# A change to a kernel

A Trainium2 kernel in raw Bass. Each change is traced through the code before it is run; then its result is given, and at the end why.

## The inputs

From the reference program:

~~~python
D_MODEL = 1024
BATCH = 1
SEQ = 512
DEPTH = 2
GRID_W = 64
CTX_LEN = 256
N_MIXERS = 2
N_ATTN_LAYERS = (DEPTH + N_MIXERS - 1) // N_MIXERS
N_RET_LAYERS = DEPTH // N_MIXERS
HEAD_DIM = 64
N_HEADS = D_MODEL // HEAD_DIM
N_KV_HEADS = N_HEADS // 4
GQA_GROUP = N_HEADS // N_KV_HEADS
WINDOW = 128
ATTN_BLOCK = 128
ATTN_PROJ = (N_HEADS + 2 * N_KV_HEADS) * HEAD_DIM
RET_HEADS = D_MODEL // 256
RET_QK_DIM = D_MODEL // RET_HEADS
RET_V_DIM = 2 * D_MODEL // RET_HEADS
RET_VWIDTH = 2 * D_MODEL
RET_CHUNK = 128
RET_PROJ = 2 * D_MODEL + 2 * RET_VWIDTH
D_FF = -(-8 * D_MODEL // (3 * 256)) * 256
ROPE_BASE = 10000.0
EPS = 1e-6
NEG_INF = -1e30
N_GROUPS = 4
GROUP_W = D_MODEL // N_GROUPS
HEADS = 4
HEAD_DIM_2 = GROUP_W // HEADS
CHUNK = 128
DIFF_QK = HEAD_DIM_2 // 2
ROT_HALF = DIFF_QK // 2
ROPE_THETA = 10000.0
Q_BLOCK = 128
D_FF_2 = 2816
G_AU, G_AV, G_BX, G_BB, G_BC, G_CF, G_DQ, G_DK, G_DV = range(9)
IN_COLS = 9 * GROUP_W
KV_COL0 = G_DK * GROUP_W
def setup_inputs(seed=0):
    out = dict(first_inputs(seed))
    for name, value in second_inputs(seed + 1).items():
        if name != "x":
            out[name + "_2"] = value
    return out
def setup_inputs(seed=0):
    import zlib
    import numpy as np
    out = dict(_drawn_inputs(seed))
    spreads = {}
    factors = {'norm1_g': 6.986,
     'norm2_g': 5.839,
     'attn_q_norm': 8.0,
     'attn_k_norm': 8.0,
     'attn_sink': 8.0,
     'ret_gn_g': 8.0,
     'norm1_g_2': 5.331,
     'norm2_g_2': 26.606,
     'gmlp_bs_2': 64.0,
     'lambda_q1_2': 41.89,
     'lambda_k1_2': 5.937,
     'lambda_q2_2': 119.643,
     'lambda_k2_2': 8.0,
     'subln_g_2': 200.0,
     'final_g_2': 23.787,
     'gmlp_ws_2': 2.704}
    for name, (base, spread) in spreads.items():
        noise = np.random.default_rng([zlib.crc32(name.encode()), seed]).standard_normal(out[name].shape)
        drawn = base * np.exp(spread * noise) if base else spread * noise
        out[name] = jnp.asarray(drawn.astype(out[name].dtype))
    for name, factor in factors.items():
        out[name] = (out[name] * factor).astype(out[name].dtype)
    return out
~~~

## The kernel

This version passes the check below. Parts that the changes do not touch are left out, as marked.

~~~python
from contextlib import ExitStack
import concourse.bass as bass
from concourse import mybir
import numpy as np
ALU = mybir.AluOpType
ACT = mybir.ActivationFunctionType
F32 = mybir.dt.float32
F32R = mybir.dt.float32r
BF16 = mybir.dt.bfloat16
AX = mybir.AxisListType.X
P = 128
D = 1024
KT = D // P
S = 512
# ... lines 15 to 19 left out
LAST = [len(c) - 1 for c in CHUNKS]
HALVED = (0, 2)
TAIL_AT = 4
WIDE_DOWN = (0, 4, 4, 3)
EARLY = [(3, v) for v in range(16)]
MORE = ((), (2, 5), (2, 5))
H = 512
RING = 6
Q = 384
NV = 6 * D // P
NA = 6 * D // 512
A0 = 4
EPS = 1e-6
UNIT = KT * P
ALL = ((0, S, 0), (S, T, 1))
IMG = ((0, S, 0),)
U0 = -(S + P)
# ... lines 37 to 43 stand in the diff
        self.handles, self.n = {}, {}
    def handle(self, name):
        if name not in self.handles:
            self.handles[name] = self.ctx.enter_context(self.nc.semaphore(name))
            self.n[name] = 0
        return self.handles[name]
    def up(self, name, event, by=1):
        h = self.handle(name)
        self.n[name] += by
        self.values[name, event] = self.n[name]
        return h, by
# ... lines 55 to 60 stand in the diff
    return (3 if ch == 0 else 0) if l in HALVED else CHUNKS[l][ch]
def halves_order(l, ch):
    js = range(plain(l, ch), CHUNKS[l][ch])
    out = []
    for j in js:
        if j == js[0]:
            out += [(j, 1), (j, 2), (j, 6), (j, 7), (j, 5)]
        elif j < js[-1]:
            out += [(j, 1), (j - 1, 3), (j - 1, 4), (j, 6), (j, 7), (j, 2), (j, 5)]
        else:
            out += [(j, 1), (j - 1, 3), (j - 1, 4), (j, 6), (j, 7), (j, 5), (j, 2), (j, 4), (j, 3)]
    return out
def side(l, j, nj):
    return (nj - 1 - j) % 2 if l in HALVED else 0
def plan_units():
    units, first = [], {}
# ... lines 77 to 97 left out
        self.keys, self.place, self.before, self.pairs = [], {}, {}, []
# ... lines 99 to 144 left out
        self.before[key] = max(held)[1] if held else None
# ... lines 146 to 160 left out
class Memory:
    def __init__(self, nc, ctx, W):
# ... lines 163 to 165 left out
        self.X = t("X", [P, KT, T])
# ... lines 167 to 177 left out
        self.CAC = t("CAC", [P, 2, KT, 32])
        self.CIN = t("CIN", [P, 2, KT, 2])
# ... lines 180 to 182 left out
        self.ONE = t("ONE", [P, P])
        self.EPSC = t("EPSC", [P, 1])
        self.LG = t("LG", [P, 8])
        self.CW = t("CW", [P, 2, FT, 3])
        self.FG = t("FG", [P, KT])
        self.PS = [ctx.enter_context(nc.psum_tensor(f"PS{b}", [P, 1024], F32)) for b in range(4)]
        self.LT = [self.MOD[:, 3, 4 * i:4 * i + 4, :].rearrange("p a b -> p (a b)") for i in range(4)]
# ... lines 190 to 200 left out
    def tile(self, name, shape, dt=F32):
        n = 2 if dt == BF16 else 4
        for s in shape[1:]:
            n *= s
        out = self.nc.alloc_sbuf_tensor_at(name, shape, dt, offset=self.top)
# ... lines 206 to 221 left out
    def first_ada(self, stage):
        self.AR0 = []
        for i, at in enumerate(FIRST_ADA):
            self.top = stage + at
            self.AR0.append(self.tile(f"AR0{i}", [P, 4, 512]))
        self.top = stage + FIRST_ADA[1] + 4 * 2048
        self.EV0 = self.tile("EV0", [P, 512])
    def feed_forward(self):
        t, stage = self.tile, self.top
        self.WK = [t(f"WK{i}", [P, T]) for i in range(4)]
# ... lines 232 to 380 left out
def square_place(M, tag, k):
    return M.SQ4[k - 4] if tag == "1b" else M.WK[k % 2]
# ... lines 383 to 393 left out
    return M.NORM[tag in ("1a", "2a", "3a", "final")][:2]
# ... lines 395 to 398 left out
    return M.NORM[tag in ("1a", "2a", "3a", "final")][2][(KT * g + k) % 5][:, 0:b - a]
# ... lines 400 to 457 left out
                at["up", ch, j] = tiles
# ... lines 459 to 468 left out
def tensor_program(PE, M, on, FIRST):
    PS, HH, HL, WH, WL = M.PS, M.HH, M.HL, M.hi, M.lo
    def product(u, dst, src, nk, segs, after=None, ready=None, between=None):
# ... lines 472 to 474 left out
        hi, lo = src
# ... lines 476 to 509 left out
    def product_tail(u, src, nk, tag, after):
        hi, lo = src
# ... lines 512 to 522 left out
    def mean_part(tag, g, i):
        a, b, _ = groups(tag)[g]
        left = KT - alone(tag)
        PE.wait_ge(*(on("squared", (tag, alone(tag) + i - 1, g)) if i else on("square_summed", piece(tag, alone(tag) - 1, g))))
        t = square_place(M, tag, alone(tag) + i - 1)[:, a:b] if i else M.WK[2][:, a:b]
        mm = PE.matmul(mean_place(PS, tag)[:, a:b], M.ONE[:, :], t, start=(i == 0), stop=(i == left))
# ... lines 529 to 563 left out
                    mm.then_inc(*on.up("product", u + v))
    def product_rows(u, nk, k0, width, tiles, dst, first, last, ready=None, paired=False, event=None, between=None, done=True):
        PE.wait_ge(*on("w_lo", u))
        for at in range(nk * len(tiles)):
            if between:
                between(at)
            k, m = (at // len(tiles), tiles[at % len(tiles)]) if ready else (at % nk, tiles[at // nk])
            if ready and m == tiles[0]:
                PE.wait_ge(*on(ready[0], (*ready[1:], k0 + k)))
            for i, (h, w) in enumerate(((HH, WH), (HH, WL), (HL, WH))):
                mm = PE.matmul(dst(m), h[:, k0 + k, m * P:(m + 1) * P], w(u)[:, k * width:(k + 1) * width],
                               start=(first and k == 0 and i == 0 and not (paired and m % 2)),
                               stop=(last and k == nk - 1 and i == 2 and not (paired and m % 2 == 0)))
            if event and k == nk - 1 and event(m):
                mm.then_inc(*on.up(*event(m)))
        if done:
# ... lines 580 to 586 stand in the diff
                mm = PE.matmul(M.acc[32 * q:32 * q + 32, :], M.CAC[:, l // 2, 4 * half + q, :], buf[half][:, q, :],
                               start=(half == 0), stop=(half == 1))
            mm.then_inc(*on.up("ada_sum", (l, nb, half)))
    def ada_turn(l, nb, ev):
        PE.wait_ge(*on("ada_copied", (l, nb)))
        for s in range(4):
            c = FIRST_PARTS[nb] * 8 + 2 * s
            mm = PE.matmul(M.tr[:, c:c + 2], ev[:, s * P:(s + 1) * P], M.SEL[:, :],
                           start=True, stop=True)
        mm.then_inc(*on.up("ada_turned", (l, nb)))
    def before_part(l, nb):
        return (l, nb - 1) if nb else (l - 1, NA - 1) if l else None
    def first_mean_square():
# ... lines 600 to 609 stand in the diff
        if k == 2:
            ada_turn(0, 2, M.EV0)
            first_part(3)
        if k == 3:
            ada_turn(0, 3, M.EV0)
    def project(l, segs, between=None):
        u = FIRST["out", l]
        if l == 0:
            PE.wait_ge(*on("o_lo", (5, 1)))
        if l:
            product_pair(u, PS, segs, ("mix_lo", l), between)
        for n in range(2 * (l > 0), KT - 2):
            product(u + n, PS[n % 2], (HH, HL), KT, segs, ("x_out", (l, n - 2)) if n > 1 else None)
        product_tail(u + KT - 2, (HH, HL), KT, f"{l}b", [("x_out", (l, n)) for n in (KT - 4, KT - 3)])
    def halves(l, ch):
        up, nj, c0 = FIRST["up", l, ch], CHUNKS[l][ch], start(l, ch)
# ... lines 626 to 714 left out
    def context_mean(k):
        if k == 5:
            PE.wait_ge(*on("context_squared", 0))
            PE.matmul(mean_place(PS, "2a")[:, S:T], M.ONE[:, :], M.WK[2][:, S:T], start=True, stop=True).then_inc(
                *on.up("mean_square", ("2a", 0)))
    def attention():
        u = FIRST["qkv"]
        buf = (flat(M.aV, 0, 8).rearrange("p (a n) -> p a n", a=4), M.aAR)
# ... lines 723 to 728 left out
        def beside(p, at, squares_at, turn_at):
            if at == squares_at and p != 1:
                square_sum(p)
            if at == turn_at and p > 1:
                ada_turn(0, A0 + QK[p], M.aKF)
        product_pair(u, PS, ALL, ("h_lo", "0a", 0), beside_first)
        for p in range(2, 10):
# ... lines 736 to 740 left out
            ada_sum(0, A0 + QK[p], buf, (0, A0 + QK[p] - 1))
        for half in range(2):
# ... lines 743 to 746 left out
        for step in range(HEADS + LAG + 2):
# ... lines 748 to 871 left out
    def mixers(l):
# ... lines 873 to 946 left out
        for step in range(len(heads) + 3):
# ... lines 948 to 975 left out
            else:
                fourier(step - 6 * pace)
            j = step - 2
            if 0 <= j < len(heads):
                PE.wait_ge(*on("d_prob", (l, j)))
                PE.wait_ge(*(on("d_turned", (l, j - 1)) if j else on("dv_copied", (l, 1))))
                if j > 3 and j % 4 == 0:
                    PE.wait_ge(*on("d_out", (l, heads[j - 4][0])))
                for m in range(heads[j][2]):
                    mm = PE.transpose(PS[2][:, m * P:(m + 1) * P], M.dP[0][j % 3][:, m * P:(m + 1) * P], M.dID[:, :])
                mm.then_inc(*on.up("d_transposed", (l, j)))
        def square_sums(k):
            for t in range(2 if k == 2 else 0):
                PE.wait_ge(*on("o_squared", (l, t)))
                PE.wait_ge(*(on("mix_lo", (l, 5)) if t else on("d_out", (l, heads[-1][0]))))
                for a, b, _ in segs:
# ... lines 992 to 999 stand in the diff
    attention()
    project(0, ALL)
    feed_forward(0)
    retention()
    feed_forward(1)
    for l in (2, 3):
        project(l, segments(l), mixers(l))
        feed_forward(l)
    for i in range(2):
        mean_part("final", 1, i)
def scalar_program(AC, M, on, FIRST, W):
    PS, X, HH, MOD = M.PS, M.X, M.HH, M.MOD
    COPY, SQUARE, IDENT, EXP = ACT.Copy, ACT.Square, ACT.Identity, ACT.Exp
    def refill(place):
        for u in W.batch.get(place, ()):
            refill_one(u)
# ... lines 1016 to 1026 left out
    def ada_copy(l, nb, ev):
        AC.wait_ge(*on("ada_sum", (l, nb, 1)))
        if nb:
            AC.wait_ge(*on("ada_turned", (l, nb - 1)))
        AC.activation(ev, M.acc, COPY).then_inc(*on.up("ada_copied", (l, nb)))
    def rsqrt(tag, dst, var, tmp, ready):
        AC.wait_ge(*on(*ready))
        AC.activation(dst, var, ACT.Abs_reciprocal_sqrt, bias=M.EPSC[:, 0:1]).then_inc(*on.up("rsqrt", tag))
        AC.wait_ge(*on("rsqrt", tag))
        AC.activation(tmp, dst, SQUARE, scale=0.5 ** 0.5).then_inc(*on.up("rsqrt_half", tag))
    def square(tag, k, n):
        AC.activation(M.WK[k % 2][:, 0:n], X[:, k, 0:n], SQUARE).then_inc(*on.up("squared", (tag, k)))
# ... lines 1039 to 1043 left out
    def first_norm():
        for k in range(KT):
# ... lines 1046 to 1052 left out
            for a, b, j in ALL:
                i = AC.activation(t[:, a:b], t[:, a:b], IDENT, bias=MOD[:, 0, k, j:j + 1], scale=M.SCL[:, 0, 0, k, j:j + 1])
# ... lines 1055 to 1057 left out
    def tail_square(tag, k, g):
# ... lines 1059 to 1061 left out
        AC.activation(square_place(M, tag, k)[:, a:b], X[:, k, a:b], SQUARE).then_inc(*on.up("squared", (tag, k, g)))
# ... lines 1063 to 1140 left out
    def turned_high(l, n):
        AC.wait_ge(*on("t_raw", (l, n)))
        if n == 3:
            AC.wait_ge(*on("product", FIRST["up", l, 0] + 2 * plain(l, 0) - 1))
            dst, src = HH[:, 0:4, Q:T], M.TF[:, 4:8, 0:Q]
        else:
            dst, src = M.XH[:, n], M.X2[:, :, :] if n == 1 else M.XF[:, n]
        AC.activation(dst, src, COPY).then_inc(*on.up("t_hi", (l, n)))
    def halves(l, ch, ada):
        up, nj, c0 = FIRST["up", l, ch], CHUNKS[l][ch], start(l, ch)
# ... lines 1151 to 1154 left out
        def place(j):
            s = side(l, j, nj)
            return M.WK[2 * s], M.WK[2 * s + 1], half_banks(PS, s)
# ... lines 1158 to 1164 left out
        def silu(j, h):
            SG = place(j)[0][:, h * Q:h * Q + Q]
            AC.wait_ge(*on("joined", (l, c0 + j, 7 if h else 4)))
            AC.activation(SG, SG, ACT.Silu).then_inc(*on.up("gate_half", (l, c0 + j, h)))
# ... lines 1169 to 1172 left out
        def middle(j):
            AC.wait_ge(*on("joined", (l, c0 + j, 4)))
            AC.activation(PS[3][:, 0:T], place(j)[0][:, :], COPY, scale=M.CW[:, l - 2, c0 + j, 1:2]).then_inc(
                *on.up("conv_mid", (l, c0 + j)))
        def conv_silu(j):
            AC.wait_ge(*on("gate_taken_conv", (l, c0 + j)))
            AC.activation(place(j)[0][:, :], PS[3][:, 0:T], ACT.Silu).then_inc(*on.up("gate_silu", (l, c0 + j)))
# ... lines 1180 to 1182 left out
        for q, (_, _) in enumerate(order):
# ... lines 1184 to 1196 left out
            if ch == 0 and i == 1 and j == js[1]:
                AC.wait_ge(*on("cb_load", ada))
                AC.activation(M.CB[:, :, :], M.CB[:, :, :], ACT.Silu).then_inc(*on.up("cb", ada))
# ... lines 1200 to 1221 left out
    def feed_forward(l, ada, tag):
# ... lines 1223 to 1225 left out
        for ch, nj in enumerate(CHUNKS[l]):
            up, down, c0 = FIRST["up", l, ch], FIRST["down", l, ch], start(l, ch)
            for j in range(plain(l, ch)):
                jj, u, s = c0 + j, up + 2 * j, side(l, j, nj)
                SG, HF = M.WK[2 * s], M.WK[2 * s + 1]
# ... lines 1231 to 1237 left out
                if l < 2:
                    AC.activation(SG[:, 0:n], gate[:, 0:n], ACT.Silu).then_inc(*on.up("gate_taken", (l, jj)))
                else:
                    AC.activation(SG[:, 0:n], gate[:, 0:n], COPY, scale=M.CW[:, l - 2, jj, 1:2]).then_inc(*on.up("conv_mid", (l, jj)))
# ... lines 1242 to 1244 left out
                    AC.activation(SG[:, 0:n], SG[:, 0:n], ACT.Silu).then_inc(*on.up("gate_silu", (l, jj)))
                if jj == 0 and ada is not None and l not in HALVED:
                    AC.wait_ge(*on("cb_load", ada))
                    AC.activation(M.CB[:, :, :], M.CB[:, :, :], ACT.Silu).then_inc(*on.up("cb", ada))
# ... lines 1249 to 1257 left out
            if l in HALVED:
                halves(l, ch, ada)
# ... lines 1260 to 1270 left out
    def attention():
        u = FIRST["qkv"]
        def key_high(half):
            src = M.aQ[:, 6 + half, :]
            AC.wait_ge(*on("rope", 8 + half))
            AC.wait_ge(*on("rope_ctx", 8 + half))
            for g in range(2):
                own, other = slice(64 * g, 64 * g + 64), slice(64 - 64 * g, 128 - 64 * g)
                kg = M.aK[:, 2 * half + g, :, :]
                for i, (a, b) in enumerate(((0, L), (L, T))):
                    AC.activation(kg[own, 0, a:b], src[own, a:b], COPY).then_inc(*on.up("k_hi", (half, g, i)))
                    AC.activation(kg[other, 1, a:b], src[own, a:b], COPY).then_inc(*on.up("k_hi2", (half, g, i)))
        for p, n in enumerate(QK):
# ... lines 1284 to 1290 left out
            AC.activation(M.aSQ[:, :], PS[p % 2][:, 0:T], SQUARE).then_inc(*on.up("q_squared", n))
            refill(u + p + 2)
            if n < 8:
                ada_copy(0, A0 + n, M.aKF[:, 0:512])
# ... lines 1295 to 1298 left out
                AC.wait_ge(*on("k_hi2", (n - 6, 1, 1)))
            dst = M.aQ[:, n, S:T] if n < 8 else M.aQ[:, n - 2, 0:L]
            AC.activation(dst, raw[:, S:T], COPY).then_inc(*on.up("rope_ctx", n))
            if p in (3, 4):
                key_high(p - 3)
        def stack(b, g):
            own = slice(64 * g, 64 * g + 64)
            dst = M.aQS[b % 2][:].rearrange("p (t g) n -> p g t n", g=2)
            if b > 1:
                AC.wait_ge(*on("a_scores", 16 * b - 17))
            AC.activation(dst[own, g], M.aQ[own, :, b * P:(b + 1) * P], COPY).then_inc(*on.up("q_hi", (b, g)))
        AC.wait_ge(*on("rope", QK[-1]))
        for g in range(2):
            stack(0, g)
        for v in range(2):
            refill(u + 12 + v)
        for i in range(3):
# ... lines 1316 to 1321 stand in the diff
                w = len(keys(i // 16)) * P
                AC.wait_ge(*on("a_transposed", i))
                if i > 3:
                    AC.wait_ge(*on("a_values", (i - 4) // 2))
                AC.activation(M.aPT[i % 4][:, 0:w], PS[2][:, 0:w], COPY).then_inc(*on.up("a_turned", i))
            i = step
            if i < HEADS:
                b, n = i // 16, i % 16
                w = len(keys(b)) * P
                AC.wait_ge(*on("a_max", i))
                AC.wait_ge(*on("a_sink", i))
                AC.activation(M.aP[i % 4][:, 0:w + 1], M.aP[i % 4][:, 0:w + 1], EXP, bias=M.aNM[:, n:n + 1], scale=-1.0,
                              accum_out=M.aRSM[:, n:n + 1]).then_inc(*on.up("a_exp", i))
                if n in (4, 9) and b < 5:
                    stack(b + 1, n // 9)
            i = step - LAG - 3
# ... lines 1338 to 1343 left out
    def retention():
# ... lines 1345 to 1352 left out
        for h in range(4):
# ... lines 1354 to 1362 left out
            for e in range(2):
                refill(u + 6 + e)
                AC.wait_ge(*on("product", u + 4 + e))
                AC.activation(M.rG[:, e, :], bank(PS, 1 + 2 * e), ACT.Silu).then_inc(*on.up("r_gate", (h, e)))
            refill(u + 8)
            lf, lb = M.LG[:, h:h + 1], M.LG[:, h + 4:h + 5]
            AC.wait_ge(*on("r_dist", (h, 1)))
            AC.activation(M.rDC[:, :], M.rDC[:, :], EXP, scale=lf).then_inc(*on.up("r_decay_exp", (h, 0)))
            AC.activation(M.rTMP, M.rTMP, EXP, scale=lb).then_inc(*on.up("r_decay_exp", (h, 1)))
# ... lines 1372 to 1387 left out
            def gate(e):
                AC.wait_ge(*on("product", u + 8 + e))
                AC.activation(M.rG[:, e, :], bank(PS, 2 * e - 4), ACT.Silu).then_inc(*on.up("r_gate", (h, e)))
# ... lines 1391 to 1396 left out
            for e in range(4):
                AC.wait_ge(*on("r_values", (h, e)))
                AC.activation(M.rSQ[:, e, :], bank(PS, RS_BANKS[e]), SQUARE).then_inc(*on.up("r_squared", (h, e)))
# ... lines 1400 to 1426 left out
    def mixers(l):
# ... lines 1428 to 1438 left out
        for q, t in enumerate((T1, T2)):
            mm = nt // 2
            AC.activation(t[:, 0:mm * L], flat(M.AV, q * mm, (q + 1) * mm), SQUARE).then_inc(*on.up("av_squared", (l, q)))
# ... lines 1442 to 1447 left out
        for p in range(ROWS_AT):
# ... lines 1449 to 1451 left out
            if p == 5:
                AC.wait_ge(*on("lambda_dots", l))
                AC.activation(M.LAM[:, 0:2], M.LAM[:, 0:2], EXP).then_inc(*on.up("lambda_exp", l))
# ... lines 1455 to 1459 left out
        def middle(v):
            AC.wait_ge(*on("conv_product", (l, v)))
            AC.activation(T2[:, 0:n], T1[:, 0:n], COPY, scale=M.SW[:, v, 1:2]).then_inc(*on.up("sconv_mid", (l, v)))
# ... lines 1463 to 1491 left out
        for step in range(len(heads) + 3):
# ... lines 1493 to 1507 left out
            if j < len(heads):
                w = heads[j][2] * P
                for mp in range(2):
                    p = M.dP[mp][j % (3 - mp)][:, 0:w]
                    AC.wait_ge(*on("d_max", (l, j, mp)))
                    AC.activation(p, p, EXP, bias=M.dNM[:, j % 4, mp:mp + 1], scale=-1.0,
                                  accum_out=M.dRL[:, j % 4, mp:mp + 1]).then_inc(*on.up("d_exp", (l, j, mp)))
            if step < 6 * pace and step % pace == pace - 1:
                z_copy(ROWS_AT + step // pace)
            if step in (2 * pace + 1, 5 * pace + 1):
                middle(step // (3 * pace))
            if step >= 6 * pace:
                fourier(step - 6 * pace)
        N = [*M.dP[0], M.dP[1][0]]
        AC.wait_ge(*on("d_out", (l, heads[-1][0])))
        for t in range(2):
            AC.activation(N[t][:, 0:n], M.OD[:, t, 0:n], SQUARE).then_inc(*on.up("o_squared", (l, t)))
        for t in range(2):
            rsqrt(("o", l, t), N[2 + t][:, 0:n], PS[2 + t][:, 0:n], N[t][:, 0:n], ("o_square_sum", (l, t)))
# ... lines 1527 to 1543 stand in the diff
    refill(1)
    ada_copy(0, 1, M.EV0[:, :])
    first_norm()
    attention()
    project(0, "0b", T)
    norm("0b", 0, 1, lambda v, g: ("x_out", (0, KT - 2 + v, g)), FIRST["up", 0, 0])
    feed_forward(0, 1, "1a")
    norm("1a", 1, 0, lambda v, g: ("x_down", (0, LAST[0], KT - 2 + v, g)), FIRST["ret"])
    retention()
    norm("1b", 1, 1, lambda v, g: ("r_out", (3, 2 + v, g)), FIRST["up", 1, 0])
    feed_forward(1, 2, "2a")
    norm_image(FIRST["zin", 2])
    for l in (2, 3):
        n = segments(l)[-1][1]
        mixers(l)
        AC.wait_ge(*on("mix_lo", (l, 7)))
        project(l, f"{l}b", n)
# ... lines 1561 to 1565 left out
def vector_program(VE, M, on, FIRST, W):
    PS, X, HH, HL, MOD, SCL = M.PS, M.X, M.HH, M.HL, M.MOD, M.SCL
# ... lines 1568 to 1573 left out
    def step(ins, event):
        ins.then_inc(*on.up("step", event))
        VE.wait_ge(*on("step", event))
# ... lines 1577 to 1584 left out
        for which in range(2):
# ... lines 1586 to 1602 left out
    def ada_bias(l):
        VE.wait_ge(*on("ada_taken", ada_order(l - 1)[-1]))
        for j in range(2):
            n = NV if j in ada_columns(l, NV - 1) else 2 * KT
            i = VE.tensor_tensor(MOD[:, l, 0:n, j], MOD[:, l, 0:n, j], M.ADB[:, l, 0:n], ALU.add)
        step(i, ("mod", l, 0))
        scales(l, 0, 0, NV)
    def newton(tag, dst, var, tmp):
        VE.wait_ge(*on("rsqrt_half", tag))
        step(VE.scalar_tensor_tensor(tmp, var, EPS, tmp, ALU.add, ALU.mult), ("newton", tag))
        VE.scalar_tensor_tensor(dst, tmp, 1.5, dst, ALU.subtract, ALU.mult, reverse0=True).then_inc(*on.up("rms", tag))
        VE.wait_ge(*on("rms", tag))
    def first_norm():
        newton("0a", M.RI[:, 0:T], PS[2][:, 0:T], M.RS[:, 0:T])
        def scaled(k):
            if k > 4:
# ... lines 1619 to 1624 stand in the diff
                for j in range(2):
                    i = VE.tensor_tensor(MOD[:, 0, v:v + 4, j], tr[:, v:v + 4, j], M.ADB[:, 0, v:v + 4], ALU.add)
            step(i, ("mod", 0, ("first", k0)))
            for j in range(2):
                i = VE.scalar_tensor_tensor(SCL[:, 0, 0, k0:k0 + 4, j], MOD[:, 0, KT + k0:KT + k0 + 4, j], 1.0,
                                            M.GN[:, 0, 0, k0:k0 + 4], ALU.add, ALU.mult)
            step(i, ("scl", 0, ("first", k0)))
        def low(k):
            VE.wait_ge(*on("h_hi", ("0a", 0, k)))
            VE.tensor_tensor(HL[:, k, :], M.TT[k % 5][:, :], HH[:, k, :].bitcast(F32),
                             ALU.subtract).then_inc(*on.up("h_lo", ("0a", 0, k)))
        scaled(0)
        scaled(1)
        refill(0)
        refill(1)
        finish(0)
# ... lines 1641 to 1653 left out
    def scaled(tag, l, which, g, k):
# ... lines 1655 to 1659 left out
        VE.scalar_tensor_tensor(scaled_tile(M, tag, g, k), X[:, k, a:b], SCL[:, l, which, k, j:j + 1], RI[:, a:b],
# ... lines 1661 to 1729 left out
    def last_norm():
        def scale(g, tiles):
            a, b, _ = groups("final")[g]
            for k in tiles:
                VE.scalar_tensor_tensor(X[:, k, a:b], X[:, k, a:b], M.FG[:, k:k + 1], norm_tiles(M, "final")[0][:, a:b], ALU.mult,
# ... lines 1735 to 1739 left out
        scale(0, range(4))
        update(0, 1)
        scale(0, range(4, KT))
        update(1, 1)
        root("final", 1)
        scale(1, range(KT))
    def down(l, ch, m, segs, src):
        VE.wait_ge(*on("product", FIRST["down", l, ch] + m))
        for a, b, j in segs:
            i = VE.scalar_tensor_tensor(X[:, m, a:b], src[:, a:b], MOD[:, l, 40 + m, j:j + 1], X[:, m, a:b], ALU.mult, ALU.add)
        i.then_inc(*on.up("x_down", (l, ch, m)))
    def down_tail(l, tag):
        def update(v, g):
# ... lines 1753 to 1755 left out
            VE.scalar_tensor_tensor(X[:, m, a:b], tail_place(PS, tag, v, g), MOD[:, l, 40 + m, j:j + 1], X[:, m, a:b],
                                    ALU.mult, ALU.add).then_inc(*on.up("x_down", (l, LAST[l], m, g)))
        return update
    def out_tail(l):
        def update(v, g):
# ... lines 1761 to 1763 left out
            VE.scalar_tensor_tensor(X[:, n, a:b], tail_place(PS, f"{l}b", v, g), MOD[:, l, 16 + n, j:j + 1], X[:, n, a:b],
                                    ALU.mult, ALU.add).then_inc(*on.up("x_out", (l, n, g)))
        return update
    def retention_tail(v, g):
        a, b, _ = groups("1b")[g]
        VE.wait_ge(*(on("product", FIRST["ret"] + 62 + v) if g else on("tail", ("1b", v))))
        for e in range(2):
            f = 4 + 2 * v + e
            i = VE.scalar_tensor_tensor(X[:, f, a:b], PS[v][:, 512 * g + L * e:512 * g + L * e + L], MOD[:, 1, 16 + f, 0:1],
                                        X[:, f, a:b], ALU.mult, ALU.add)
        i.then_inc(*on.up("r_out", (3, 2 + v, g)))
    def project(l, segs):
        u = FIRST["out", l]
        for n in range(KT - 2):
            VE.wait_ge(*on("product", u + n))
            for a, b, j in segs:
                i = VE.scalar_tensor_tensor(X[:, n, a:b], PS[n % 2][:, a:b], MOD[:, l, 16 + n, j:j + 1], X[:, n, a:b],
# ... lines 1781 to 1786 stand in the diff
        dst, a, b = ((M.XF[:, 0], M.TF[:, 0:4, Q:T], M.TF[:, 0:4, 0:Q]), (M.X2[:, :, :], M.TF[:, 4:8, Q:T], M.XF[:, 0]),
                     (M.XF[:, 2], M.TF[:, 4:8, Q:T], M.TF[:, 0:4, Q:T]),
                     (M.TF[:, 4:8, 0:Q], M.TF[:, 4:8, 0:Q], M.X2[:, :, :]))[n]
        if n in (1, 3):
            VE.wait_ge(*on("t_raw", (l, n // 2)))
        VE.tensor_tensor(dst, a, b, ALU.subtract).then_inc(*on.up("t_raw", (l, n)))
    def turned_low(l, n):
        VE.wait_ge(*on("t_hi", (l, n)))
        if n == 3:
            dst, src, hi = HL[:, 0:4, Q:T], M.TF[:, 4:8, 0:Q], HH[:, 0:4, Q:T]
        else:
            dst, src, hi = M.XL[:, n], M.X2[:, :, :] if n == 1 else M.XF[:, n], M.XH[:, n]
        VE.tensor_tensor(dst, src, hi.bitcast(F32), ALU.subtract).then_inc(*on.up("t_lo", (l, n)))
    def weight_sum(u, i):
        up, gate, SF, before = M.WR[u % 3], M.WR[(u + 1) % 3], M.SF, W.pair_before[u]
        if before is not None and i != 7:
# ... lines 1803 to 1814 left out
    def halves(l, ch, ada):
        up, nj, c0 = FIRST["up", l, ch], CHUNKS[l][ch], start(l, ch)
# ... lines 1817 to 1821 left out
        def place(j):
            s = side(l, j, nj)
            return M.WK[2 * s], M.WK[2 * s + 1], half_banks(PS, s)
# ... lines 1825 to 1865 left out
        for q in range(len(order)):
# ... lines 1867 to 1906 left out
            if i == 1 and ("up", ch, j) in slots:
                if ch == 0:
                    VE.wait_ge(*on("cb", ada))
                ada_tiles(l, slots["up", ch, j])
# ... lines 1911 to 1922 left out
    def feed_forward(l, ada):
        segs = segments(l)
        n = segs[-1][1]
        slots = ada_slots(l) if ada is not None else {}
        for ch, nj in enumerate(CHUNKS[l]):
            up, first, c0 = FIRST["up", l, ch], FIRST["down", l, ch], start(l, ch)
            for j in range(plain(l, ch)):
                jj, u, s = c0 + j, up + 2 * j, side(l, j, nj)
                SG, HF = M.WK[2 * s], M.WK[2 * s + 1]
# ... lines 1932 to 1946 left out
                if ada is not None and l not in HALVED:
                    if jj == 0:
                        VE.wait_ge(*on("cb", ada))
                    ada_tiles(l, slots["up", ch, j][:1])
# ... lines 1951 to 1972 left out
                if ada is not None and l not in HALVED:
                    ada_tiles(l, slots["up", ch, j][1:])
            if l in HALVED:
                halves(l, ch, ada)
            for m in range(KT if ch < LAST[l] else KT - 1 if l == 1 else KT - 2):
# ... lines 1978 to 1991 left out
                if ada is not None:
                    ada_tiles(l, slots.get(("down", ch, m), ()))
                if ada is not None and ch == LAST[l] and m == 0:
                    ada_bias(ada)
    def attention():
        u = FIRST["qkv"]
        VE.wait_ge(*on("table", "attention"))
        def key_low(half):
            src = M.aQ[:, 6 + half, :]
            for g in range(2):
                own, other = slice(64 * g, 64 * g + 64), slice(64 - 64 * g, 128 - 64 * g)
                kg = M.aK[:, 2 * half + g, :, :]
                for i, (a, b) in enumerate(((0, L), (L, T))):
                    hi = kg[own, 0, a:b].bitcast(F32)
                    VE.wait_ge(*on("k_hi", (half, g, i)))
                    VE.tensor_tensor(kg[own, 1, a:b], src[own, a:b], hi, ALU.subtract)
                    VE.tensor_tensor(kg[other, 0, a:b], src[own, a:b], hi, ALU.subtract).then_inc(*on.up("k_lo", (half, g, i)))
# ... lines 2009 to 2020 left out
            if n in (6, 7):
                VE.wait_ge(*on("k_hi2", (n - 6, 1, 1)))
                VE.wait_ge(*on("k_lo", (n - 6, 1, 1)))
            dst = M.aQ[:, n, 0:S] if n < 8 else M.aQ[:, n - 2, L:T]
            VE.tensor_tensor(dst, raw[:, 0:S], M.aT2[:, :], ALU.add).then_inc(*on.up("rope", n))
            if p in (3, 4):
                key_low(p - 3)
        def stack(b, g):
            own, other = slice(64 * g, 64 * g + 64), slice(64 - 64 * g, 128 - 64 * g)
            dst = M.aQS[b % 2][:].rearrange("p (t g) n -> p g t n", g=2)
            VE.wait_ge(*on("q_hi", (b, g)))
            VE.tensor_tensor(dst[other, g], M.aQ[own, :, b * P:(b + 1) * P], dst[own, g].bitcast(F32),
                             ALU.subtract).then_inc(*on.up("q_stacked", (b, g)))
        VE.wait_ge(*on("rope", QK[-1]))
        for g in range(2):
            stack(0, g)
        ada_finish(0, 2, 4 * A0, NV)
# ... lines 2038 to 2043 stand in the diff
        VE.wait_ge(*on("aSK", 0))
        for at in range(HEADS + LAG + 5):
            i = at
            if i < HEADS:
                b, n = i // 16, i % 16
                w = len(keys(b)) * P
                VE.wait_ge(*on("a_scores", i))
                m0 = P if b == 0 or b > 3 else 0
                if i > 3:
                    VE.wait_ge(*on("a_transposed", i - 4))
                VE.tensor_tensor_reduce(M.aP[i % 4][:, 0:w], PS[n % 2][:, 0:w], M.aMK[:, m0:m0 + w], -0.125,
                                        M.aSK[:, n:n + 1], ALU.add, ALU.min, M.aNM[:, n:n + 1]).then_inc(*on.up("a_max", i))
            i = at - 1
            if 0 <= i < HEADS:
                b, n = i // 16, i % 16
                w = len(keys(b)) * P
                VE.wait_ge(*on("a_exp", i))
# ... lines 2061 to 2073 left out
    def retention():
# ... lines 2075 to 2096 left out
        for h in range(4):
# ... lines 2098 to 2189 left out
            for n in range(4 if h < 3 else 2):
                half = n % 2
                VE.wait_ge(*on("product", o + n))
                for v in range(2):
                    f = 2 * n + v
                    i = VE.scalar_tensor_tensor(X[:, f, 0:S], PS[half][:, 512 * v:512 * v + 512], MOD[:, 1, 16 + f, 0:1],
                                                X[:, f, 0:S], ALU.mult, ALU.add)
                i.then_inc(*on.up("r_out", (h, n)))
                refill(o + 2 + n)
    def mixers(l):
# ... lines 2200 to 2225 left out
            VE.tensor_scalar(LAM[:, 2:3], LAM[:, 2:3], lam0, -1.0, ALU.add, ALU.mult).then_inc(*on.up("step", ("lambda", l, 2)))
            VE.tensor_scalar(M.SLG[:, :], M.SLG[:, :], 1.0 - lam0, None, ALU.mult).then_inc(*on.up("step", ("subln", l)))
# ... lines 2228 to 2281 left out
        def low(k, a, b, src, event):
            VE.wait_ge(*on("mix_hi", event))
            VE.tensor_tensor(HL[:, k, a:b], src, HH[:, k, a:b].bitcast(F32), ALU.subtract).then_inc(*on.up("mix_lo", event))
# ... lines 2285 to 2315 left out
                step(VE.reciprocal(sums, sums), ("d_sum", l, j))
                VE.tensor_tensor(sums[:, 1:2], sums[:, 1:2], LAM[:, 2:3], ALU.mult)
                step(VE.tensor_scalar(p0[:, 0:w], p0[:, 0:w], sums[:, 0:1], None, ALU.mult), ("d_first", l, j))
                VE.scalar_tensor_tensor(p0[:, 0:w], p1[:, 0:w], sums[:, 1:2], p0[:, 0:w], ALU.mult,
                                        ALU.add).then_inc(*on.up("d_prob", (l, j)))
            if 0 < at <= 6 * pace and at % pace == 0:
                refill(u + mix_place(ROWS_AT + at // pace - 1) + 2)
            for v in range(2):
                if at in (pace * (3 * v + 2), pace * (3 * v + 2) + 2):
                    conv(v, (at - pace * (3 * v + 2)) // 2)
                if at == pace * (3 * v + 3):
                    conv(v, 2)
            fourier(at - 6 * pace)
        N = [*M.dP[0], M.dP[1][0]]
        for t in range(2):
            newton(("o", l, t), N[2 + t][:, 0:n], PS[2 + t][:, 0:n], N[t][:, 0:n])
            VE.scalar_tensor_tensor(M.OD[:, t, 0:n], M.OD[:, t, 0:n], M.SLG[:, 0:1], N[2 + t][:, 0:n],
# ... lines 2333 to 2343 stand in the diff
        step(VE.tensor_tensor(s1, s1, z, ALU.mult), "log2")
        step(VE.tensor_tensor(s2, s1, s1, ALU.mult), "log3")
        step(VE.tensor_scalar(series, s2, 1.0 / 17, 1.0 / 15, ALU.mult, ALU.add), "log4")
        for n in (13, 11, 9, 7, 5, 3, 1):
            step(VE.tensor_tensor(series, series, s2, ALU.mult), ("log5", n))
            step(VE.tensor_scalar(series, series, 1.0 / n, None, ALU.add), ("log6", n))
        step(VE.tensor_tensor(series, series, s1, ALU.mult), "log7")
        step(VE.tensor_scalar(LG, LG, 0.0, None, ALU.min), "log8")
        step(VE.scalar_tensor_tensor(LG, series, -2.0, LG, ALU.mult, ALU.add), "log9")
# ... lines 2353 to 2360 stand in the diff
    norm("0b", 0, 1, out_tail(0), FIRST["up", 0, 0])
    feed_forward(0, 1)
    norm("1a", 1, 0, down_tail(0, "1a"), FIRST["ret"])
    retention()
    norm("1b", 1, 1, retention_tail, FIRST["up", 1, 0])
    feed_forward(1, 2)
    norm_image(FIRST["zin", 2])
    for l in (2, 3):
        mixers(l)
        project(l, segments(l))
        norm(f"{l}b", l, 1, out_tail(l), FIRST["up", l, 0])
        feed_forward(l, 3 if l == 2 else None)
        if l == 2:
            norm("3a", 3, 0, down_tail(2, "3a"), FIRST["zin", 3])
    last_norm()
def pool_program(PO, M, on, dram):
    X, WK = M.X, M.WK
    def squares(tag, n):
        PO.memset(WK[2][:, 0:n], 0.0).then_inc(*on.up("square_summed", (tag, -1)))
# ... lines 2380 to 2383 left out
        for event, a, b, k in pieces:
            PO.wait_ge(*on("squared", event))
            PO.wait_ge(*on("square_summed", done))
            PO.tensor_tensor(WK[2][:, a:b], WK[2][:, a:b], WK[k % 2][:, a:b], ALU.add).then_inc(*on.up("square_summed", event))
            done = event
    def modulation(f, n):
        order = ada_order(f)
        if n == 0:
            PO.dma_start(flat(M.CB, 0, 2), dram["cb"][min((f + 1) // 2, 1)]).then_inc(*on.up("cb_load", f + 1, 16))
        if n > 1:
            PO.wait_ge(*on("ada_taken", order[n - 2]))
        l, v = order[n]
        PO.dma_start(M.AT[n % 2][:, :], dram["adat"][l - 1, v]).then_inc(*on.up(f"mod_load{n % 2}", (l, v), 16))
    def feed_forward(l):
        PO.wait_ge(*(on("t_lo", (l, 3)) if l in HALVED else on("h_lo", (f"{l}b", 1, KT - 1))))
        for n in range(len(ada_order(l))):
            modulation(l, n)
    def context_square(k):
        SUM = WK[2][:, S:T]
        if k == 0:
            PO.wait_ge(*on("x_load", 1))
            PO.tensor_tensor(SUM, X[:, 0, S:T], X[:, 0, S:T], ALU.mult).then_inc(*on.up("context_step", 0))
            return
        t = WK[k % 2][:, S:T]
        if k > 2:
            PO.wait_ge(*on("context_step", (k - 2, 1)))
        PO.tensor_tensor(t, X[:, k, S:T], X[:, k, S:T], ALU.mult).then_inc(*on.up("context_step", (k, 0)))
        PO.wait_ge(*on("context_step", (k, 0)))
        i = PO.tensor_tensor(SUM, SUM, t, ALU.add)
        i.then_inc(*(on.up("context_step", (k, 1)) if k < KT - 1 else on.up("context_squared", 0)))
    def attention():
        PO.wait_ge(*on("aSK", 0))
        for i in range(HEADS):
            w, n = len(keys(i // 16)) * P, i % 16
            if i > 3:
                PO.wait_ge(*on("a_transposed", i - 4))
            PO.tensor_copy(M.aP[i % 4][:, w:w + 1], M.aSK[:, n:n + 1]).then_inc(*on.up("a_sink", i))
    for t, name in ((M.CIN, "cin"), (M.SEL, "sel"), (M.LG, "decay"), (M.ADB, "adb"), (M.GN, "gn"), (M.FG, "finalg"), (M.CW, "ffnconv")):
# ... lines 2422 to 2428 stand in the diff
    feed_forward(0)
    PO.wait_ge(*on("d_lo", (0, LAST[0], CHUNKS[0][-1] - 1)))
    squares("1a", T)
    PO.wait_ge(*on("y_lo", (3, 3)))
    squares("1b", S)
    for n in range(len(ada_order(1))):
        modulation(1, n)
        if 8 <= n < 16:
            context_square(n - 8)
    PO.wait_ge(*on("d_lo", (1, LAST[1], CHUNKS[1][-1] - 1)))
    squares("2a", S)
    for l in (2, 3):
        segs = segments(l)
        PO.wait_ge(*on("mix_lo", (l, 7)))
        squares(f"{l}b", segs[-1][1])
        if l == 2:
            feed_forward(2)
        PO.wait_ge(*on("d_lo", (l, LAST[l], CHUNKS[l][-1] - 1)))
        squares("3a" if l == 2 else "final", segs[-1][1])
def sync_program(SP, M, on, FIRST, W, dram, out):
    def load(u):
        if u >= len(W.units):
            return
        tensor, i, n = W.units[u]
        if u > 2:
            for use in W.last_uses(u - 3):
                SP.wait_ge(*on(*use))
        SP.dma_start(M.WR[u % 3][:, 0:n], dram[tensor][i]).then_inc(*on.up(f"load{u % 3}", u, 16))
    def ada(l, nb, half, buf, after=None):
# ... lines 2458 to 2464 stand in the diff
    def feed_forward(l):
        for ch in range(len(CHUNKS[l])):
            for u in range(FIRST["up", l, ch], FIRST["down", l, ch] + KT):
                load(u + 3)
    xt = dram["xt"].rearrange("p (k t) -> p k t", k=KT)
    for q in range(4):
        SP.dma_start(M.X[:, 2 * q:2 * q + 2, :], xt[:, 2 * q:2 * q + 2, :]).then_inc(*on.up(f"x_load{q}", 0, 16))
# ... lines 2472 to 2479 stand in the diff
                        (M.aQG[:, :], dram["qkgain"])))
    u = FIRST["qkv"]
    buf = (M.aV[:, :, :].rearrange("p (a b) n -> p a (b n)", b=2), M.aAR[:, :, :])
    for n in range(12):
        part = {0: 0}.get(n, n - 2 if 2 < n < 10 else None)
        if part is not None:
            for half in range(2):
                ada(0, A0 + part, half, buf, (0, A0 + part - 1))
        if n == 0:
            load(2)
        load(u + n + 3)
    SP.wait_ge(*on("rope", QK[-1]))
    SP.wait_ge(*on("rope_ctx", QK[-1]))
    SP.wait_ge(*on("ada_sum", (0, NA - 1, 1)))
    for t, src in ((M.aSK[:, :], dram["sink"]), (M.aMK[:, 0:P], dram["mask"][:, 3 * P:4 * P]),
                   (M.aMK[:, 4 * P:5 * P], dram["mask"][:, 5 * P:6 * P])):
        SP.dma_start(t, src).then_inc(*on.up("mask", 0, 16))
# ... lines 2497 to 2503 left out
    for h in range(4):
        for n in range(16):
            if n == 2:
# ... lines 2507 to 2512 left out
                if h == 1:
                    SP.wait_ge(*on("h_lo", ("1a", 1, KT - 1)))
                    SP.dma_start(M.X[:, :, S:T], dram["xc2"].rearrange("p (k t) -> p k t", k=KT)).then_inc(*on.up("x_load", 1, 16))
# ... lines 2516 to 2545 left out
    for g, (a, b, _) in enumerate(groups("final")):
        for k in range(KT):
            SP.wait_ge(*on("final", (k, g)))
            SP.dma_start(out[k][:, a:b], M.X[:, k, a:b]).then_inc(*on.up("stored", 0, 16))
# ... lines 2550 to 2552 left out
    half = dim // 4
# ... lines 2554 to 2559 left out
def layout(x):
    f = np.float32
    a = {k: np.asarray(v) for k, v in x.items()}
    def cols(v):
        v = v.reshape(*v.shape[:-1], -1, P)
# ... lines 2565 to 2568 left out
    cin = np.stack([np.stack([a["c"][0], a["c_ctx"]], 0), np.stack([a["c_2"][0], a["c_ctx_2"]], 0)], 0)
    d["cin"] = cin.reshape(2, 2, KT, P).transpose(3, 0, 2, 1).reshape(P, -1)
# ... lines 2571 to 2574 left out
    sel = np.zeros((P, 2), f)
    for q in range(4):
        for j in range(2):
            sel[32 * q + j, j] = 1
    d["sel"] = sel
    w = np.concatenate([a["ada_w"], a["w_ada_2"]], 0)
    d["ada"] = w[0].reshape(2, 4, P, 12, 512).transpose(3, 0, 2, 1, 4)[FIRST_PARTS].reshape(24, P, 4, 512)
# ... lines 2582 to 2584 left out
    def units(w, kt):
        n = w.shape[1] // P
# ... lines 2587 to 2677 left out
def kernel(**inputs):
# ... lines 2679 to 2681 left out
    nc = program({k: v.shape for k, v in arrays.items()},
# ... lines 2683 to 2686 left out
~~~

## The check

Each version is built for the chip and then run in the instruction-level simulator with its race detector on. The run must end, and the outputs must be finite and agree with the reference within bounds. A version can fail by a data race, a semaphore race, a deadlock, NaN or inf, wrong values, a read of memory that it has not written, or a refusal by the build. The simulator fills memory that was never written with NaN and refuses most reads of bytes that still belong to an earlier tile. The race detector takes semaphore waits and drains, with what follows from them, as order. Queue order serves between TensorE's matmuls and transposes, except in the row-tile case below; on another engine it does not order a compute instruction's write after an earlier compute instruction's read, whatever the distance. It also counts as data races, when nothing orders them, two engines on one PSUM bank and 32-partition quadrant, reads included; two matmuls from different row tiles of one tiling mode into one bank and quadrant; and two Pool instructions in which different Q7 cores both read or both write the same 16 partitions, the cores being counted from each operand's start partition. A wait on an engine's compute instruction covers its earlier compute instructions. Most reads of SBUF or PSUM bytes last written under another tensor's name are refused, padding included.

## Change 1, to the kernel above

~~~diff
--- before.py
+++ after.py
@@ -37,7 +37,7 @@
 NU = L + S - U0
 NB = 5 * P + 1
 FIRST_PARTS = [0, 2, 1, *range(3, NA)]
-FIRST_ADA = (30720, 38912, 63488, 87584)
+FIRST_ADA = (30720, 38912, 49152, 57344, 65536, 73728, 87584, 95776)
 class Signals:
     def __init__(self, nc, ctx, values, final):
         self.nc, self.ctx, self.values, self.final = nc, ctx, values, final
@@ -55,6 +55,8 @@
     def __call__(self, name, event):
         v = self.values[name, event] if self.final else self.values.get((name, event), 1)
         return self.handle(name), v
+def ada_slot(nb, half):
+    return 2 * (nb if nb < A0 else nb % 2) + half
 def start(l, ch):
     return sum(CHUNKS[l][:ch])
 def plain(l, ch):
@@ -580,7 +582,7 @@
             mm.then_inc(*on.up("product", u))
     def ada_sum(l, nb, buf, before):
         for half in range(2):
-            PE.wait_ge(*on(f"ada_load{2 * (nb % 2) + half}", (l, nb)))
+            PE.wait_ge(*on(f"ada_load{ada_slot(nb, half)}", (l, nb)))
             if half == 0 and before is not None:
                 PE.wait_ge(*on("ada_copied", before))
             for q in range(4):
@@ -600,10 +602,10 @@
         for k in range(KT):
             PE.wait_ge(*on("squared", ("0a", k)))
             for a, b, _ in ALL:
-                mm = PE.matmul(PS[2][:, a:b], M.ONE[:, :], M.WK[k % 3][:, a:b], start=(k == 0), stop=(k == KT - 1))
+                mm = PE.matmul(PS[2][:, a:b], M.ONE[:, :], M.WK[k % 4][:, a:b], start=(k == 0), stop=(k == KT - 1))
             mm.then_inc(*on.up("x_square_sum", k))
     def first_part(nb):
-        ada_sum(0, nb, M.AR0[2 * (nb % 2):2 * (nb % 2) + 2], before_part(0, nb))
+        ada_sum(0, nb, M.AR0[2 * nb:2 * nb + 2], before_part(0, nb))
     def beside_first(k):
         if k == 1:
             first_part(2)
@@ -992,8 +994,8 @@
                     mm = PE.matmul(PS[2 + t][:, a:b], M.dBD[:, :], (M.dP[0][0], M.dP[0][1])[t][:, a:b], start=True, stop=True)
                 mm.then_inc(*on.up("o_square_sum", (l, t)))
         return square_sums
+    first_mean_square()
     PE.wait_ge(*on("c_ready", 0))
-    first_mean_square()
     for nb in range(2):
         first_part(nb)
         ada_turn(0, nb, M.EV0)
@@ -1316,6 +1318,8 @@
             AC.wait_ge(*(on("v_rows", i) if i < 2 else on("product", u + 11)))
             a = (2, 4, 0)[i]
             AC.activation(flat(M.aV, a, a + 2), bank(PS, V_PLACES[i]), COPY).then_inc(*on.up("aV", i))
+        AC.wait_ge(*on("step", "abs"))
+        AC.activation(M.LT[0], M.LT[1], EXP, scale=-1.0).then_inc(*on.up("decay_exp", 0))
         for step in range(HEADS + LAG + 4):
             i = step - LAG
             if 0 <= i < HEADS:
@@ -1527,17 +1531,15 @@
         for t in range(2):
             AC.wait_ge(*on("o_scaled", (l, t)))
             AC.activation(HH[:, 6 + t, 0:n], M.OD[:, t, 0:n], COPY).then_inc(*on.up("mix_hi", (l, 6 + t)))
-    AC.wait_ge(*on("c_zero", 0))
-    AC.wait_ge(*on("small", 0))
-    AC.activation(M.CAC[:, :, :, 0:2], M.CIN[:, :, :, :], ACT.Silu).then_inc(*on.up("c_ready", 0))
-    AC.wait_ge(*on("step", "abs"))
-    AC.activation(M.LT[0], M.LT[1], EXP, scale=-1.0).then_inc(*on.up("decay_exp", 0))
     for k in range(KT):
         if k % 2 == 0:
             AC.wait_ge(*on(f"x_load{k // 2}", 0))
-        if k > 2:
-            AC.wait_ge(*on("x_square_sum", k - 3))
-        AC.activation(M.WK[k % 3][:, :], X[:, k, :], SQUARE).then_inc(*on.up("squared", ("0a", k)))
+        if k > 3:
+            AC.wait_ge(*on("x_square_sum", k - 4))
+        AC.activation(M.WK[k % 4][:, :], X[:, k, :], SQUARE).then_inc(*on.up("squared", ("0a", k)))
+    AC.wait_ge(*on("c_zero", 0))
+    AC.wait_ge(*on("c_load", 0))
+    AC.activation(M.CAC[:, :, :, 0:2], M.CIN[:, :, :, :], ACT.Silu).then_inc(*on.up("c_ready", 0))
     rsqrt("0a", M.RI[:, 0:T], PS[2][:, 0:T], M.RS[:, 0:T], ("x_square_sum", KT - 1))
     ada_copy(0, 0, M.EV0[:, :])
     refill(0)
@@ -1619,6 +1621,7 @@
                 VE.wait_ge(*on("h_lo", ("0a", 0, k - 5)))
             VE.tensor_tensor(M.TT[k % 5][:, :], X[:, k, :], M.RI[:, :], ALU.mult).then_inc(*on.up("h_scaled", ("0a", 0, k)))
         def finish(k0):
+            VE.wait_ge(*on("small", 0))
             VE.wait_ge(*on("ada_turned", (0, 1 + k0 // 2)))
             tr = M.tr.rearrange("p (v j) -> p v j", j=2)
             for v in (k0, KT + k0):
@@ -1781,6 +1784,8 @@
                                             ALU.mult, ALU.add)
             i.then_inc(*on.up("x_out", (l, n)))
             refill(u + n + 2)
+            if l == 0 and n == 1:
+                log_sigmoid()
     def turned(l, n):
         tag = f"{l}b"
         VE.wait_ge(*on("h_whole", (tag, 1, 3 if n == 0 else KT - 1)))
@@ -2038,6 +2043,7 @@
         for v in range(2):
             refill(u + 12 + v)
         VE.wait_ge(*on("rope_ctx", QK[-1]))
+        log_sigmoid_abs()
         VE.memset(M.aMK[:, P:4 * P], 0.0)
         VE.wait_ge(*on("mask", 0))
         VE.tensor_scalar(M.aSK[:, :], M.aSK[:, :], -1.0, None, ALU.mult).then_inc(*on.up("aSK", 0))
@@ -2333,11 +2339,13 @@
                                     ALU.mult, ALU.mult).then_inc(*on.up("o_scaled", (l, t)))
         for t in range(2):
             low(6 + t, 0, n, M.OD[:, t, 0:n], (l, 6 + t))
+    def log_sigmoid_abs():
+        s1, LG = M.LT[1], M.LG[:, :]
+        step(VE.tensor_scalar(s1, LG, -1.0, None, ALU.mult), "neg")
+        step(VE.tensor_tensor(s1, s1, LG, ALU.max), "abs")
     def log_sigmoid():
         z, s1, s2, series = M.LT
         LG = M.LG[:, :]
-        step(VE.tensor_scalar(s1, LG, -1.0, None, ALU.mult), "neg")
-        step(VE.tensor_tensor(s1, s1, LG, ALU.max), "abs")
         VE.wait_ge(*on("decay_exp", 0))
         step(VE.tensor_scalar(s1, z, 2.0, None, ALU.add), "log0")
         step(VE.reciprocal(s1, s1), "log1")
@@ -2353,8 +2361,6 @@
     VE.memset(M.ONE[:, :], 1.0 / D)
     VE.memset(M.EPSC[:, :], EPS)
     VE.memset(M.CAC[:, :, :, :], 0.0).then_inc(*on.up("c_zero", 0))
-    VE.wait_ge(*on("small", 0))
-    log_sigmoid()
     first_norm()
     attention()
     project(0, ALL)
@@ -2422,7 +2428,8 @@
         ap = t[:, :] if len(t.shape) == 2 else t[:].rearrange(
             {3: "p a b -> p (a b)", 4: "p a b c -> p (a b c)"}[len(t.shape)])
         src = dram[name]
-        PO.dma_start(ap, src if len(src.shape) == 2 else src.rearrange("p a b c -> p (a b c)")).then_inc(*on.up("small", 0, 16))
+        PO.dma_start(ap, src if len(src.shape) == 2 else src.rearrange("p a b c -> p (a b c)")).then_inc(
+            *on.up("c_load" if name == "cin" else "small", 0, 16))
     attention()
     PO.wait_ge(*on("o_lo", (5, 1)))
     squares("0b", T)
@@ -2458,7 +2465,7 @@
         if after is not None:
             SP.wait_ge(*on("ada_sum", (*after, half)))
         SP.dma_start(buf[half], dram["ada"][(nb + l * NA) * 2 + half]).then_inc(
-            *on.up(f"ada_load{2 * (nb % 2) + half}", (l, nb), 16))
+            *on.up(f"ada_load{ada_slot(nb, half)}", (l, nb), 16))
     def table(name, loads):
         for t, src in loads:
             SP.dma_start(t, src).then_inc(*on.up("table", name, 16))
@@ -2472,8 +2479,8 @@
     buf = [t[:, :, :] for t in M.AR0]
     for nb in range(A0):
         for half in range(2):
-            ada(0, nb, half, buf[2 * (nb % 2):2 * (nb % 2) + 2], (0, nb - 2) if nb > 1 else None)
-        if nb == 0:
+            ada(0, nb, half, buf[2 * nb:2 * nb + 2])
+        if nb == 1:
             load(0)
             load(1)
     table("attention", ((M.aCOS[:, :], dram["cos64"]), (M.aSIN[:, :], dram["sin64"]), (M.aBD[:, :], dram["bd64"]),
~~~

### Trace

1. The diff, hunk by hunk.
- `FIRST_ADA` goes from 4 to 8 offsets, so `M.AR0` has 8 tiles of 8192 bytes.
- `ada_slot` gives semaphores `ada_load0..7` for nb < 4, and `2 * (nb % 2) + half` after that.
- `ada_sum` on PE waits on `ada_load{ada_slot}`.
- `first_mean_square` reads `WK[k % 4]`, and `first_part` reads `AR0[2 * nb:2 * nb + 2]`.
- On PE, `first_mean_square()` moves in front of the `c_ready` wait.
- The ACT `decay_exp` moves into attention, between `aV` and the score loop.
- ACT squares come first, over four `WK` tiles. The Silu of `CIN` follows them and waits on `c_load` instead of `small`.
- VE `finish` gains a wait on `small`.
- `log_sigmoid()` moves to `project(0)` at n == 1, and `log_sigmoid_abs()` moves to attention.
- At the start of VE, the `small` wait and `log_sigmoid()` are gone.
- The Pool load of `cin` increments `c_load`; the other six tables increment `small`.
- SP `ada` uses the new slots, its first eight loads have no `after`, and `load(0)`, `load(1)` come after nb 1.

2. Tile extents. The offsets give 30720–38912, 38912–47104, 49152–57344, 57344–65536, 65536–73728, 73728–81920, 87584–95776 and 95776–103968. `EV0` sits at `FIRST_ADA[1] + 4 * 2048` = 47104 and takes 2048 bytes, up to 49152. These nine do not overlap each other. The places of the attention tables, `TT` and `RI` are in left-out lines, so their overlap with the new extents stays undecided.

3. Slot semaphores. nb = 0 half 0 is slot 0, nb = 3 half 1 is slot 7, nb = 4 half 0 is slot 0 again with target 32, and nb = 5 half 0 is slot 2. Can the nb 4 load meet PE's wait for nb 0? SP issues it after `on("ada_sum", (0, 3, 0))`, and PE passed the nb 0 wait long before that. Within one slot the loads stay apart in time. Closed.

4. k = 0..3 write `WK[0..3]` with no wait on PE. k = 4 waits for `x_square_sum` 0 and reuses `WK[0]`; k = 7 waits for 3 and reuses `WK[3]`. PE reads `WK[k % 4]` after `squared` k. The ring itself agrees on both sides.

5. The moved PE call. The first matmul is now `PE.matmul(PS[2][:, a:b], M.ONE[:, :], M.WK[k % 4][:, a:b], ...)`, after only `PE.wait_ge(*on("squared", ("0a", k)))`. Who writes `M.ONE`, and does PE know? The writer is VE: `VE.memset(M.ONE[:, :], 1.0 / D)`, followed by the `EPSC` and `CAC` memsets, the last of which increments `c_zero`.
Before the change, PE waited for `c_ready` first. ACT raised that after waiting for `c_zero`, and a wait on VE's later instruction covers the `ONE` memset.
Now ACT's squares wait only for `x_load0..3` before k = 0, 2, 4, 6 and, from k = 4 on, for PE's `x_square_sum`, and SP raises the `x_load` semaphores without any wait on VE in the printed lines. ACT's `c_zero` wait stands after all eight squares. For k = 0, PE's order is x_load0 → squared 0 → matmul, and no VE event is in it.
The same holds for k = 7, since ACT's wait there is on PE itself. The start of `tensor_program` shows only assignments and function definitions, and the call follows `return square_sums` directly. So the PE read of `ONE` and the VE write of `ONE` have no order. In time the memset probably finishes well before the 2 µs class load of X, so the bytes are likely right, but nothing orders them.

6. The split of `small`. Pool issues cin, sel, decay, adb, gn, finalg and ffnconv. The old ACT wait on `small` covered all seven, and PE inherited it through `c_ready`. PE's `ada_turn` reads `M.SEL[:, :]` after `on("ada_copied", (l, nb))` only.
For nb 0 that event comes from ACT, which has waited for `c_zero`, `c_load`, `x_square_sum` 7 and `ada_sum`. `c_load` counts the cin DMA alone. The Trainium skill's page "DMA: Bandwidth & Descriptors" says that DMAs through the same engine or queue are not ordered, and that the completion semaphore is the order available.
The new `small` wait is on VE in `finish`, just before its wait for `ada_turned` (0, 1), and it raises nothing that PE waits for before `ada_turn(0, 0, ...)`. So the `sel` DMA write against the PE read is a second unordered pair.

7. Other readers of the small tables. VE reads `ADB` and `GN` in `finish`, after the new wait (target 6 · 16 = 96). `LG` is read by `log_sigmoid_abs` later on VE, after that same wait. ACT reads `CIN` after `c_load` = 16. `EPSC` is read by `rsqrt` after `c_zero`. `CAC` is read by PE after `c_ready`. These close.

8. The decay chain. VE in attention raises step "abs" after `rope_ctx` of the last QK, and ACT waits for it after `aV`. Could this deadlock? VE's steps before it need `rope_ctx` and the stack events, which ACT issues before `aV`; SP's mask loads do not depend on it. ACT then writes `LT[0]`, and VE reads it at `project(0)` n = 1 after `decay_exp`. `LT` lies in `MOD[:, 3, ...]`, and no printed write of layer 3's modulation comes before `project(0)` ends. No cycle appears.

9. SP waits that went away. The old loads for nb 2 and 3 waited for `ada_sum`, which put the attention tables after the mean-square matmuls too. Now `table("attention", ...)` follows eight unwaited loads. Whether a table lies over `WK` depends on left-out lines. It would be another race at most and does not alter the class.

10. Weighing. The first fault met is `M.ONE`, read by PE's first matmul with no order after VE's memset. `M.SEL`, read by `ada_turn(0, 0)` without a wait on the `sel` load, comes second. Both miss their ordering on every schedule. The reads probably see the written bytes in time, so an unwritten read is less likely than a detector report. The forecast is a data race.

Verdict before the run: it fails with a data race (chance of passing: 3 in 100).

### Result

The version failed with a data race.

~~~text
RaceCondition: Single-core race (core 0)
READ(ONE_65) without proper synchronization with prior op WRITE(ONE_65) which is DVE instruction #1, but this READ is only synchronized with DVE instructions through #0.
Prior Instruction I-24236 : DVE Memset out=[dt.float32@ONE_65_set:[[128, 128], [1, 128]]] mode=Const constant=981467136 
Current Instruction I-218 :  PE Matmult wait:S[squared]>=1 out=[dt.float32@PS2_set:[[1024, 128], [1, 512]]] in=[dt.float32@WK0_108_set:[[768, 128], [1, 512]], dt.float32@ONE_65_set:[[128, 128], [1, 128]]] start_tensor_calc=True stop_tensor_calc=False tile_size=(128, 128) tile_position=(0, 0) 
~~~

## Trying a fix

Step 5 found it: DVE instruction #1 is the memset of `M.ONE` (`ONE_65`), and PE's I-218 is the k = 0 mean-square matmul on `WK0_108`, waiting only for `squared` >= 1. Waiting on `c_zero` covers that memset. Step 6's `M.SEL` read likewise needs `small`.

~~~diff
--- before.py
+++ after.py
@@ -995,8 +995,11 @@
                 mm.then_inc(*on.up("o_square_sum", (l, t)))
         return square_sums
+    PE.wait_ge(*on("c_zero", 0))
     first_mean_square()
     PE.wait_ge(*on("c_ready", 0))
     for nb in range(2):
         first_part(nb)
+        if nb == 0:
+            PE.wait_ge(*on("small", 0))
         ada_turn(0, nb, M.EV0)
     attention()
~~~

`c_zero` follows the `ONE` memset on VE, and `small` reaches its full 96 only when the `sel` load has landed, so both PE reads gain order. VE and Pool raise them without waiting for PE, so no cycle arises, and no semaphore is added. The risk left is a hidden fault: the new `FIRST_ADA` places, or the attention table loads that lost their waits, may overlap left-out tensors. A pass is somewhat more likely than not. Chance of passing: 73 in 100.

The patched version passed the check.

The pass confirms the ordering of both reads, `M.ONE` through `c_zero` and `M.SEL` through `small`, though no run tested the second wait alone. The patched version was not run on a chip. The patch cures the fault; its `small` wait also holds PE for five tables that `ada_turn` does not read. ACT could instead wait for `c_zero` before its first square. The overlap risk in the forecast was a guess at left-out lines.

## Why change 1 failed

The deciding rule comes from the message and the stated check: only waits and drains, with what follows from them, order two engines. Before the change, PE's wait on `c_ready` carried ACT's waits on `c_zero` and `small`, and so protected both constants. The Trainium skill's architecture overview says that engines synchronize only through semaphores and that unsynced access to the same memory is a real hazard, so the chip is exposed too. The load of X likely outlasts the memset, but nothing guarantees it.

The trace in hindsight. The forecast was right. Step 5 decided it: it found no VE event in front of the first matmul, which is the pair reported. Step 6's second pair, the `sel` load against `ada_turn`, rests on the code: the patched version orders it with the `small` wait, but no run shows that race by itself. Step 2's doubt about tile overlap and step 9's about the attention tables rested on left-out lines; the patched version keeps those offsets and that load order, so its pass settles them for the checker. The same pass supports step 8's finding of no cycle. Step 5's remark that the bytes are likely right is a guess about timing.

To carry over. When a consumer is moved in front of a wait, or a shared load semaphore is split, list every operand whose writer that wait covered indirectly, constants and small tables included, and find a chain of waits, kept or new, that still orders each read after its write.
